# A change to a kernel

A Trainium2 kernel in raw Bass. Each change is traced through the code before it is run; then its result is given, and at the end why.

## The inputs

From the reference program:

~~~python
D_MODEL = 1024
BATCH = 1
SEQ = 256
DEPTH = 2
N_BRANCH = 4
MIX_W = D_MODEL // N_BRANCH
HEAD_DIM = 64
CONV_A_K = 31
NA_HEADS = MIX_W // HEAD_DIM
NA_ROWS = 8
NA_COLS = 16
GRID_W = 64
DIL_HEADS = MIX_W // HEAD_DIM
DIL_PAIRS = ((128, 1), (512, 4), (2048, 16))
SWA_Q_HEADS = MIX_W // HEAD_DIM
SWA_KV_HEADS = SWA_Q_HEADS // 2
SWA_WINDOW = 128
Q_BLOCK = 128
ROPE_THETA = 500000.0
ROPE_DIMS = HEAD_DIM // 4
D_FF = 2816
FFN_CONV_K = 3
EPS = 1e-6
NEG_INF = -1e30
IN_SIZES = (
    N_BRANCH * D_MODEL,
    2 * MIX_W,
    3 * NA_HEADS * HEAD_DIM,
    3 * DIL_HEADS * HEAD_DIM,
    SWA_Q_HEADS * HEAD_DIM,
    2 * SWA_KV_HEADS * HEAD_DIM,
)
N_IN = sum(IN_SIZES)
IN_SPLITS = [int(s) for s in np.cumsum(IN_SIZES)[:-1]]
DEPTH_2 = 1
CHUNK = 128
SSD_INNER = D_MODEL
SSD_HEADDIM = 64
SSD_HEADS = SSD_INNER // SSD_HEADDIM
SSD_GROUPS = 2
SSD_STATE = 128
SSD_CONV = 4
SSD_CONV_DIM = SSD_INNER + 2 * SSD_GROUPS * SSD_STATE
LRU_WIDTH = D_MODEL
LRU_BLOCKS = 4
def setup_inputs(seed=0):
    out = dict(first_inputs(seed))
    for name, value in second_inputs(seed + 1).items():
        if name != "x":
            out[name + "_2"] = value
    return out
def setup_inputs(seed=0):
    import zlib
    import numpy as np
    out = dict(_drawn_inputs(seed))
    spreads = {}
    factors = {'g_mix': 3.23,
     'gate_b': 8.0,
     'a_conv_b': 4.246,
     'a_ln_g': 3.628,
     'a_ln_b': 8.0,
     'na_qn': 8.0,
     'na_kn': 8.0,
     'na_rpb': 3.077,
     'dil_qn': 8.0,
     'dil_kn': 8.0,
     'swa_qn': 8.0,
     'swa_kn': 8.0,
     'swa_sink': 8.0,
     'ffn_conv_b': 4.457,
     'norm_mix_2': 3.556,
     'ssd_conv_b_2': 5.661,
     'ssd_norm_2': 29.068,
     'lru_conv_b_2': 8.386,
     'lru_b_a_2': 35.22,
     'lru_b_i_2': 50.322,
     'norm_ffn_2': 14.743,
     'ffn_conv_b_2': 21.062,
     'norm_final_2': 23.243,
     'ssd_d_2': 64.0}
    for name, (base, spread) in spreads.items():
        noise = np.random.default_rng([zlib.crc32(name.encode()), seed]).standard_normal(out[name].shape)
        drawn = base * np.exp(spread * noise) if base else spread * noise
        out[name] = __import__('jax').numpy.asarray(drawn.astype(out[name].dtype))
    for name, factor in factors.items():
        out[name] = (out[name] * factor).astype(out[name].dtype)
    return out
~~~

## The kernel

This version passes the check below. Parts that the changes do not touch are left out, as marked.

~~~python
from contextlib import ExitStack, contextmanager
import numpy as np
import concourse.bass as bass
from concourse import mybir
F32 = mybir.dt.float32
F32R = mybir.dt.float32r
ALU = mybir.AluOpType
ACT = mybir.ActivationFunctionType
AX = mybir.AxisListType.X
P = 128
T = 256
D = 1024
CH = D // P
# ... lines 14 to 16 left out
RING = 4
HD = 64
NG1 = 4
QKT = 11
VT = 5
TAPS = 31
# ... lines 23 to 34 left out
def columns(widths):
    at, out = 0, {}
# ... lines 37 to 40 left out
P1, NP1 = columns([("g_mix", CH), ("g_ffn", CH), ("gate_b", 4 * CH), ("conv_w", 2 * TAPS), ("conv_b", 2),
                   ("ln_g", 2), ("ln_b", 2), ("qk_g", QKT), ("sink", 4), ("ffn", 8 * FF1)])
SSD_T = 12
# ... lines 44 to 49 left out
P2, NP2 = columns([("g_mix", CH), ("g_ffn", CH), ("g_out", CH), ("ssd_conv", 5 * SSD_T), ("dt_bias", 1), ("a_log", 1),
# ... lines 51 to 58 left out
class Desk:
    def __init__(self, eng, name, per_trip, found):
        self.eng, self.name, self.per_trip, self.found = eng, name, per_trip, found
        self.n, self.loops, self.n_loops, self.last = {}, [], 0, None
# ... lines 63 to 69 left out
    def skip(self, sem, k=1, role="wait"):
        self.n[(sem.name, role)] = self.n.get((sem.name, role), 0) + k * STEP.get(sem.name, 1)
    def next(self, sem, k=1, role="wait"):
        self.skip(sem, k, role)
        return self.value(sem, role)
    def inc(self, sem, k=1):
        self.skip(sem, k, "made")
        self.last = sem
        return k * STEP.get(sem.name, 1)
    def made(self, sem, back=0):
        return self.value(sem, "made", back)
# ... lines 81 to 84 left out
        before = dict(self.n)
# ... lines 86 to 93 left out
def program(nc, t, per_trip, found, blocks=3):
    with ExitStack() as ctx:
        def sb(name, n, dt=F32):
            return ctx.enter_context(nc.sbuf_tensor(name, [P, n], dt))
        def signal(name, step=1):
            sem = ctx.enter_context(nc.semaphore(name))
            STEP[sem.name] = step
            return sem
        raw = [sb(f"raw{s}", D) for s in range(RING)]
        w_hi = [sb(f"w_hi{s}", D, F32R) for s in range(RING)]
        w_lo = [sb(f"w_lo{s}", D, F32R) for s in range(RING)]
        h_hi, h_lo = sb("h_hi", CH * T, F32R), sb("h_lo", CH * T, F32R)
# ... lines 106 to 112 stand in the diff
                           ("consts", NK1), ("bias", 4 * 2 * T)])
        A2, NA2 = columns([("xb", CH * T), ("r", CH * T), ("i", CH * T), ("qk", CH * T), ("xbc", SSD_T * T),
                           ("xdt", 2 * D), ("cb", GROUPS * W15), ("seg", 3 * W15), ("dt", 2 * T), ("tab", 4 * HEADS),
                           ("merged", CH * T), ("consts", NK2)])
        A2R, _ = columns([("v", 2 * D), ("y", CH * T), ("p", 2 * W15)])
        arena = sb("arena", max(NA1, NA2))
        rows, rstd = sb("rows", T), sb("rstd", T)
        small = sb("small", 64)
        pre = sb("pre", 4 * T)
        mixf = sb("mixf", 2 * T)
        prm = sb("prm", max(NP1, NP2))
        psum = ctx.enter_context(nc.psum_tensor("psum", [P, 8 * 512], F32))
        def a1(name, lo, n):
            return arena[:, A1[name] + lo:A1[name] + lo + n]
        def a2(name, lo, n, parts=P, table=A2):
            lo = lo + table[name]
            return arena[0:parts, lo:lo + n] if isinstance(lo, int) else arena[0:parts, bass.ds(lo, n)]
        def ar(name, lo, n, parts=P):
            return a2(name, lo, n, parts, A2R)
        def c2(name, lo, n, parts=P):
            return a2("consts", K2[name] + lo, n, parts)
        def p2(name, lo=0, n=1, parts=P):
            lo = lo + P2[name]
            return prm[0:parts, lo:lo + n] if isinstance(lo, int) else prm[0:parts, bass.ds(lo, n)]
        def seg(h):
            return a2("seg", h % 4 * W15, W15) if h % 4 < 3 else pre[:, 0:W15]
        def ck(name, lo, n, parts=P):
# ... lines 140 to 149 stand in the diff
        raw_full = [signal(f"raw_full{s}", 16) for s in range(RING)]
        hi_ready, lo_ready = signal("hi_ready"), signal("lo_ready")
        unit_done = signal("unit_done")
        slot_free = signal("slot_free")
        gate_free = signal("gate_free")
        x_in = [signal(f"x_in{q}", 16) for q in range(4)]
        loaded, consts1_full = signal("loaded", 16), signal("consts1_full", 16)
        params_full = signal("params_full", 16)
        bias_full = signal("bias_full", 16)
        init = signal("init")
        vec, act_own = signal("vec"), signal("act_own")
# ... lines 161 to 166 stand in the diff
        bc_ready, qn_ready, pm_ready, rope_ready = (signal(n) for n in ("bc_ready", "qn_ready", "pm_ready", "rope_ready"))
        conv_ready, mean_ready = signal("conv_ready"), signal("mean_ready")
        s_ready, s_free, negm_ready, exp_ready = (signal(n) for n in ("s_ready", "s_free", "negm_ready", "exp_ready"))
        p_ready, pt_ready, pts_ready, o_ready = (signal(n) for n in ("p_ready", "pt_ready", "pts_ready", "o_ready"))
        yhi_ready, ylo_ready = signal("yhi_ready"), signal("ylo_ready")
        gsig_ready, mixf_ready = signal("gsig_ready"), signal("mixf_ready")
# ... lines 173 to 179 left out
        silu_ready, cb_ready, cbm_ready, ea_ready = (signal(n) for n in ("silu_ready", "cb_ready", "cbm_ready", "ea_ready"))
        seg_bc, seg_ready, dec_ready, m_ready, yh_ready, ys_ready = (
            signal(n) for n in ("seg_bc", "seg_ready", "dec_ready", "m_ready", "yh_ready", "ys_ready"))
        pm2_ready, rot_ready = signal("pm2_ready"), signal("rot_ready")
        act_out, prod_ready, yhi2_ready, ylo2_ready = (signal(n) for n in ("act_out", "prod_ready", "yhi2_ready", "ylo2_ready"))
        v_ready, rs_ready, rp_ready, ry_ready, ryf_ready, rsq_ready = (
# ... lines 186 to 192 stand in the diff
        @block.sync
        def _(sp):
# ... lines 195 to 201 stand in the diff
            def load(index, s):
                sp.wait_ge(hi_ready, d.next(hi_ready))
                sp.wait_ge(lo_ready, d.next(lo_ready))
                sp.dma_start(raw[s][:, :], t["units"][bass.ds(index, 1)].rearrange("a p c -> p (a c)"))\
                    .then_inc(raw_full[s], d.inc(raw_full[s]))
            for s in range(RING):
                load(RING + s, s)
            sp.dma_start(arena[:, A1["consts"]:A1["consts"] + NK1], t["consts1"]).then_inc(consts1_full, d.inc(consts1_full))
            with d.loop(total_units // RING - 2) as i:
                for s in range(RING):
                    load(i * RING + (2 * RING + s), s)
# ... lines 213 to 221 stand in the diff
        def _(pool):
            d = Desk(pool, "pool", per_trip, found)
            def low(s):
# ... lines 225 to 235 left out
        def _(act):
            d = Desk(act, "act", per_trip, found)
            units_hi = [0]
            def high(n=1):
                for _ in range(n):
                    if not d.loops and d.n.get((hi_ready.name, "made"), 0) >= total_units:
                        return
                    s = units_hi[0] % RING
                    units_hi[0] += 1
# ... lines 245 to 265 stand in the diff
                    sc = a1("sc", (2 * (p % 2) + h) * 512, 512)
                    act.wait_ge(negm_ready, d.next(negm_ready))
                    c = 8 * h
                    for r in range(2):
                        last = act.activation(sc[:, r * T:(r + 1) * T], sc[:, r * T:(r + 1) * T], ACT.Exp,
                                              bias=small[:, c + 2 + r:c + 3 + r], accum_out=small[:, c + 4 + r:c + 5 + r])
                        if r == 0:
                            last.then_inc(act_own, d.inc(act_own))
                    if q_tile >= SWA_TILE:
                        last.then_inc(act_own, d.inc(act_own))
                        head = q_tile - SWA_TILE + 2 * h
                        last = act.activation(small[:, c + 6:c + 8], small[:, c + 2:c + 4], ACT.Exp,
                                              bias=prm[:, P1["sink"] + head:P1["sink"] + head + 1])
                    last.then_inc(exp_ready, d.inc(exp_ready))
            def outputs(p):
                for h in range(2):
                    act.wait_ge(pt_ready, d.next(pt_ready))
                    act.activation(a1("pts", h * 512, 512), bank(h), ACT.Copy).then_inc(pts_ready, d.inc(pts_ready))
                act.wait_ge(o_ready, d.next(o_ready))
                act.activation(chunk(y_hi, PIECES[p][4]), bank(0, 0, T), ACT.Copy)\
                    .then_inc(yhi_ready, d.inc(yhi_ready))
            d.skip(unit_done, RING)
            act.wait_ge(init, d.next(init))
            with d.loop(DEPTH) as layer:
                def load_params1():
# ... lines 291 to 297 stand in the diff
                d.skip(unit_done, 2)
                for k in range(2):
                    high()
# ... lines 301 to 310 left out
                act.wait_ge(stat_ready, d.next(stat_ready))
                act.activation(rows[0:2 * QKT, :], psum[0:2 * QKT, 0:T], ACT.Sqrt,
                                      bias=small[0:2 * QKT, 60:61]).then_inc(sd_ready, d.inc(sd_ready))
                for g in range(EARLY):
                    high()
                    act.wait_ge(unit_done, d.next(unit_done))
                    act.activation(a1("gates", g * T, T), slot((UNITS_BEFORE + g) % RING), ACT.Sigmoid,
                                   bias=prm[:, P1["gate_b"] + g:P1["gate_b"] + g + 1]).then_inc(gate_free, d.inc(gate_free))
                high()
                exps(0)
                act.wait_ge(hf_ready, d.next(hf_ready))
                act.activation(a1("sg", 0, 2 * T), a1("conv", 0, 2 * T), ACT.Square)\
                    .then_inc(sq_ready, d.inc(sq_ready))
                act.activation(small[:, 57:58], small[:, 60:61], ACT.Sqrt)
                high()
                act.wait_ge(stat_ready, d.next(stat_ready))
                act.activation(rows[:, :], bank(1, T, T), ACT.Sqrt, bias=small[:, 60:61])\
                    .then_inc(sd_ready, d.inc(sd_ready))
                act.activation(small[:, 61:62], small[:, 60:61], ACT.Silu)
                high(2)
                for k in range(2):
                    act.wait_ge(hf_ready, d.next(hf_ready))
                    act.activation(a1("sg", k * T, T), a1("conv", k * T, T), ACT.Silu,
                                          bias=prm[:, P1["ln_b"] + k:P1["ln_b"] + k + 1])\
                                              .then_inc(act_own, d.inc(act_own))
# ... lines 336 to 349 left out
                def feed_high(b):
                    act.wait_ge(mixf_ready, d.next(mixf_ready))
                    act.activation(chunk(f_hi, b), chunk(mixf, b), ACT.Copy).then_inc(fhi_ready, d.inc(fhi_ready))
                for c in range(CH):
                    high()
                    d.skip(unit_done)
                    if c >= 2:
                        high()
                        act.wait_ge(unit_done, d.next(unit_done))
                    feed_high(c % 2)
                    if c + EARLY // 4 < CH:
# ... lines 361 to 367 stand in the diff
                        act.wait_ge(unit_done, d.next(unit_done))
                        cols = P1["ffn"] + 4 * k
                        at = (lambda o: prm[:, bass.ds(j * 8 + (cols + o), 1)])
                        act.activation(pre[:, (2 * b + k) * T:(2 * b + k + 1) * T], slot(2 * b + k), ACT.Identity,
                                              scale=at(1), bias=at(3)).then_inc(pre_ready, d.inc(pre_ready))
# ... lines 373 to 402 left out
            def softplus_exp(n, parts):
                act.wait_ge(soft_in, d.next(soft_in))
                e = small[:, 16:16 + n] if n == CH else rows[0:parts, :]
                act.activation(e, e, ACT.Exp).then_inc(soft_exp, d.inc(soft_exp))
            def parts_high(buf, c, src):
                act.wait_ge(init, 1)
                act.activation(chunk(y_hi, buf * CH + c), src, ACT.Copy).then_inc(yhi2_ready, d.inc(yhi2_ready))
# ... lines 410 to 416 stand in the diff
                middle_tap(a2("xb", c * T, T), p2("lru_conv", c * 5 + 3), p2("lru_conv", c * 5 + 4))
                if c:
                    act.wait_ge(conv_done, d.next(conv_done))
                    parts_high(1, c - 1, a2("xb", (c - 1) * T, T))
            high()
            d.skip(unit_done, 1)
# ... lines 423 to 435 left out
            for b in range(4):
                for k in range(4):
# ... lines 438 to 441 left out
                    name, bias, c = (("r", "b_a"), ("i", "b_i"))[k // 2] + (2 * b + k % 2,)
# ... lines 443 to 448 left out
            for c in range(CH):
# ... lines 450 to 456 left out
                act.activation(a2("xb", c * T, T), a2("r", c * T, T), ACT.Exp, scale=small[:, 24 + c:25 + c])\
                    .then_inc(act_own, d.inc(act_own))
# ... lines 459 to 466 left out
            def gated_branch():
                with d.loop(CH // RING * 2) as _:
                    for k in range(2):
                        act.activation(chunk(pre, k), slot(take()), ACT.Sigmoid).then_inc(act_out, d.inc(act_out))
# ... lines 471 to 473 left out
            for c in range(CH + 2):
                if c < CH:
                    act.activation(chunk(pre, c % RING), slot(take()), ACT.Gelu_apprx_tanh).then_inc(act_out, d.inc(act_out))
# ... lines 477 to 487 left out
            for c in range(CH):
                act.activation(chunk(pre, (c + 2) % RING), slot(take()), ACT.Silu).then_inc(act_out, d.inc(act_out))
                if c:
                    act.wait_ge(prod_ready, d.next(prod_ready))
                    act.activation(a2("seg", (c - 1) % 4 * T, T), a2("xbc", (c - 1) * T, T), ACT.Square)\
                        .then_inc(sq_ready, d.inc(sq_ready))
            act.wait_ge(prod_ready, d.next(prod_ready))
            act.activation(a2("seg", (CH - 1) % 4 * T, T), a2("xbc", (CH - 1) * T, T), ACT.Square)\
                .then_inc(sq_ready, d.inc(sq_ready))
# ... lines 497 to 500 left out
            for h in range(RET_H):
                for c in (2 * h, 2 * h + 1):
                    act.activation(a2("xdt", c * T, T), slot(take()), ACT.Silu).then_inc(act_out, d.inc(act_out))
                if h == 0:
                    act.wait_ge(stat_ready, d.next(stat_ready))
                    act.activation(rows[:, :], bank(0, 0, T), ACT.Sqrt, bias=small[:, 60:61])\
                        .then_inc(sd_ready, d.inc(sd_ready))
                if h >= 2:
                    head_square(h - 2)
                if h in (1, 2):
                    for q in (2 * h - 2, 2 * h - 1):
                        act.wait_ge(hf_ready, d.next(hf_ready))
# ... lines 513 to 516 left out
            for c in range(CH):
# ... lines 518 to 522 left out
                act.activation(chunk(pre, c % 2), slot(s), ACT.Sigmoid).then_inc(act_out, d.inc(act_out))
# ... lines 524 to 526 left out
                for y in RET_PARTS[c]:
                    act.wait_ge(prod_ready, d.next(prod_ready))
                    act.activation(chunk(y_hi, y), ar("y", y * T, T), ACT.Copy).then_inc(yhi2_ready, d.inc(yhi2_ready))
            def merged_high(c):
                act.wait_ge(merged_ready, d.next(merged_ready))
                act.activation(chunk(y_hi, CH + c), a2("merged", c * T, T), ACT.Copy)\
                    .then_inc(yhi2_ready, d.inc(yhi2_ready))
            for c in range(CH):
                act.activation(chunk(pre, c % 2), slot(take()), ACT.Sigmoid).then_inc(act_out, d.inc(act_out))
                high()
                d.skip(unit_done)
                next_slot()
                if c:
                    merged_high(c - 1)
# ... lines 541 to 547 stand in the diff
                act.activation(chunk(pre, b), slot(s), ACT.Identity, scale=p2("ffn", j * 4 + 2), bias=p2("ffn", j * 4 + 3))\
                    .then_inc(pre_ready, d.inc(pre_ready))
                high()
                next_slot()
                act.wait_ge(cg_ready, d.next(cg_ready))
                act.activation(chunk(pre, b), chunk(pre, b), ACT.Gelu_apprx_tanh)\
# ... lines 554 to 565 left out
            for jj in range((FF2 - 2) % RING):
                ffn2(FF2 - (FF2 - 2) % RING + jj, jj % 2)
                if jj == 0:
                    high()
# ... lines 570 to 583 stand in the diff
            n_units, n_slots = [0], [0]
            def next_slot():
                s = n_slots[0] % RING
                n_slots[0] += 1
                return s
            def mm3(out, hi, lo, r_hi, r_lo, start, stop, **kw):
                pe.matmul(out, hi, r_hi, start=start, stop=False, **kw)
                pe.matmul(out, lo, r_hi, start=False, stop=False, **kw)
                return pe.matmul(out, hi, r_lo, start=False, stop=stop, **kw)
            def blocks_of(w, k):
                return w[:, k * P:(k + 1) * P]
# ... lines 595 to 610 left out
            def value_part(part):
# ... lines 612 to 615 left out
                for half in range(2):
                    for c in range(CH // 2):
                        lo = (part * (CH // 2) + c) * T + half * P
# ... lines 619 to 622 left out
            def value_unit():
# ... lines 624 to 626 left out
                for half in range(2):
                    for c in range(CH):
                        lo = c * T + half * P
                        last = mm3(o[:, half * P:(half + 1) * P], h_hi[:, lo:lo + P], h_lo[:, lo:lo + P],
                                   blocks_of(w_hi[s], c), blocks_of(w_lo[s], c), c == 0, c == CH - 1)
                last.then_inc(unit_done, d.inc(unit_done))
            def zero_acc():
# ... lines 634 to 662 stand in the diff
                    pe.wait_ge(s_free, d.next(s_free, 2))
                for h in range(2):
                    lo, hi = h * HD, (h + 1) * HD
                    for r in range(2):
                        at = A1["qk"] + q_tile * T + r * P
# ... lines 668 to 673 left out
            def attend(p):
# ... lines 675 to 686 left out
                for h in range(2):
                    pe.wait_ge(pts_ready, d.next(pts_ready))
                    for kc in range(2):
                        av = A1["v"] + kc * VT * P + v0 + h * step
                        last = pe.matmul(psum[h * HD:(h + 1) * HD, 0:T], arena[:, av:av + HD],
                                         a1("pts", h * 512 + kc * T, T), start=(kc == 0), stop=(kc == 1))
                last.then_inc(o_ready, d.inc(o_ready))
            pe.wait_ge(init, d.next(init))
# ... lines 695 to 702 stand in the diff
                with d.loop(2) as _:
                    for _ in range(RING):
                        linear_unit(h_hi, h_lo)
# ... lines 706 to 715 left out
                last.then_inc(stat_ready, d.inc(stat_ready))
# ... lines 717 to 750 left out
                pe.wait_ge(sq_ready, d.next(sq_ready))
                for k in range(2):
                    last = pe.matmul(bank(1, T, T), ones256, a1("sg", k * T, T), start=(k == 0), stop=(k == 1))
                last.then_inc(stat_ready, d.inc(stat_ready))
# ... lines 755 to 776 left out
                with d.loop((CH - 2) // 2) as _:
                    for b in range(2):
                        branch_unit()
# ... lines 780 to 786 stand in the diff
                    linear_unit(h_hi, h_lo)
                with d.loop((FF1 - 2) // RING) as _:
                    for jj in range(RING):
                        linear_unit(h_hi, h_lo)
                        linear_unit(h_hi, h_lo)
# ... lines 792 to 798 stand in the diff
            def linear_units(n, src_hi=h_hi, src_lo=h_lo):
                with d.loop(n // RING) as _:
                    for _ in range(RING):
# ... lines 802 to 805 left out
            y1_hi, y1_lo = y_hi[:, CH * T:2 * CH * T], y_lo[:, CH * T:2 * CH * T]
# ... lines 807 to 863 left out
            def ssd_heads(k):
# ... lines 865 to 867 left out
                for h in (2 * k, 2 * k + 1):
                    lo = h % 2 * HD
# ... lines 870 to 887 left out
            def ssd_stat(c):
                pe.wait_ge(sq_ready, d.next(sq_ready))
# ... lines 890 to 918 left out
            for h in range(RET_H):
                linear_unit(h_hi, h_lo)
                if h == 0:
                    ssd_stat(CH - 2)
                    ssd_stat(CH - 1).then_inc(stat_ready, d.inc(stat_ready))
# ... lines 924 to 944 left out
            with d.loop(3) as _:
                for _ in range(2):
                    linear_unit(h_hi, h_lo)
                    linear_unit(y1_hi, y1_lo)
            gated_branch()
            pe.wait_ge(rn_ready, d.next(rn_ready, RET_H))
            zero_acc()
# ... lines 952 to 964 stand in the diff
                linear_unit(h_hi, h_lo)
            with d.loop((FF2 - 2) // RING) as _:
                for jj in range(RING):
# ... lines 968 to 970 left out
            for jj in range((FF2 - 2) % RING):
                linear_unit(h_hi, h_lo)
                linear_unit(h_hi, h_lo)
# ... lines 974 to 1006 stand in the diff
                    .then_inc(flo_ready, d.inc(flo_ready))
            def conv_taps(first, n):
                with d.loop(n) as i:
                    for k in range(2):
                        dve.wait_ge(vec, d.made(vec, 1))
                        dve.scalar_tensor_tensor(a1("conv", k * T, T), arena[:, bass.ds(i + (A1["u"] + k * (T + TAPS - 1) + first), T)], prm[:, bass.ds(i + (P1["conv_w"] + k * TAPS + first), 1)], a1("conv", k * T, T), ALU.mult, ALU.add)\
# ... lines 1013 to 1028 left out
            def softmax_scores(p):
                q_tile = PIECES[p][0]
                for h in range(2):
                    sc = a1("sc", (2 * (p % 2) + h) * 512, 512)
                    c = 8 * h
                    if p < 2:
                        bias = a1("bias", (2 * p + h) * 512, 512)
                    else:
                        bias = ck("dil" if p < 4 else "swa", 0, 512)
# ... lines 1038 to 1051 left out
            def softmax_norm(p):
                q_tile = PIECES[p][0]
                for h in range(2):
# ... lines 1055 to 1061 left out
                    dve.reciprocal(small[:, c + 4:c + 6], small[:, c + 4:c + 6]).then_inc(vec, d.inc(vec))
# ... lines 1063 to 1066 left out
            def y_low(p):
                dve.wait_ge(yhi_ready, d.next(yhi_ready))
                cy = PIECES[p][4]
                dve.tensor_tensor(chunk(y_lo, cy), bank(0, 0, T), chunk(y_hi, cy).bitcast(F32), ALU.subtract)\
                    .then_inc(ylo_ready, d.inc(ylo_ready))
            dve.memset(zero[:, :].bitcast(F32), 0.0).then_inc(vec, d.inc(vec))
# ... lines 1073 to 1082 stand in the diff
                gate_tiles[0] = EARLY
                norm(P1["g_mix"], new_params=True)
                for k in range(2):
                    dve.wait_ge(sg_ready, d.next(sg_ready))
                    lo = k * (T + TAPS - 1) + TAPS // 2
                    dve.tensor_tensor(a1("u", lo, T), slot(k), a1("sg", k * T, T), ALU.mult)\
# ... lines 1089 to 1111 left out
                dve.wait_ge(sd_ready, d.next(sd_ready))
                dve.reciprocal(rstd[0:2 * QKT, :], rows[0:2 * QKT, :]).then_inc(qr_ready, d.inc(qr_ready))
                conv_taps(QKT + VT, 6)
                def normalise(j):
                    if j % 2 == 0:
                        dve.wait_ge(bc_ready, d.next(bc_ready))
                    dve.scalar_tensor_tensor(a1("qk", j * T, T), a1("qk", j * T, T), prm[:, P1["qk_g"] + j:P1["qk_g"] + j + 1], bank(j % 8 // 2, j % 2 * T, T), ALU.mult, ALU.mult)\
                        .then_inc(qn_ready, d.inc(qn_ready))
# ... lines 1120 to 1146 left out
                for k in range(2):
                    dve.tensor_tensor(a1("conv", k * T, T), a1("conv", k * T, T), bank(1, 0, T), ALU.subtract)\
                        .then_inc(hf_ready if k else vec, d.inc(hf_ready if k else vec))
                softmax_norm(0)
                gates(2)
                dve.wait_ge(sd_ready, d.next(sd_ready))
                dve.reciprocal(rstd[:, :], rows[:, :]).then_inc(vec, d.inc(vec))
                dve.wait_ge(d.last, d.made(d.last))
                for k in range(2):
                    dve.scalar_tensor_tensor(a1("conv", k * T, T), a1("conv", k * T, T), prm[:, P1["ln_g"] + k:P1["ln_g"] + k + 1], rstd[:, :], ALU.mult, ALU.mult)\
                        .then_inc(hf_ready, d.inc(hf_ready))
# ... lines 1158 to 1172 left out
                def mix(c, b):
# ... lines 1174 to 1181 left out
                    half = a1("sc", 4 * T, 2 * T)
# ... lines 1183 to 1195 left out
                def ffn(j, b):
                    at = (lambda k, o: prm[:, bass.ds(j * 8 + (P1["ffn"] + 4 * k + o), 1)])
                    buf = [pre[:, (2 * b + k) * T:(2 * b + k + 1) * T] for k in range(2)]
# ... lines 1199 to 1228 left out
            def shifted_taps(dst, s, name, c, per, taps, final):
                dve.wait_ge(pre_ready, d.next(pre_ready))
                for k in range(1, taps):
                    if k > 1:
                        dve.wait_ge(d.last, d.made(d.last))
                    dve.scalar_tensor_tensor(dst[:, k:T], slot(s)[:, 0:T - k], p2(name, c * per + (taps - 1 - k)), dst[:, k:T], ALU.mult, ALU.add)\
                        .then_inc(final if k == taps - 1 else vec, d.inc(final if k == taps - 1 else vec))
            def release(k=1):
                dve.wait_ge(slot_free, d.made(slot_free))
                dve.memset(small[:, 59:60], 0.0).then_inc(slot_free, d.inc(slot_free, k))
            def softplus_start(src, work):
                e, s, q = work
                dve.scalar_tensor_tensor(e, src, -1.0, src, ALU.mult, ALU.min).then_inc(soft_in, d.inc(soft_in))
                dve.tensor_scalar(src, src, 0.0, None, ALU.max).then_inc(vec, d.inc(vec))
                dve.wait_ge(soft_exp, d.next(soft_exp))
                dve.tensor_scalar(s, e, 2.0, None, ALU.add).then_inc(vec, d.inc(vec))
                dve.wait_ge(d.last, d.made(d.last))
                dve.reciprocal(s, s).then_inc(vec, d.inc(vec))
# ... lines 1247 to 1250 left out
            def softplus_end(dst, src, work):
# ... lines 1252 to 1254 left out
                for k in range(15, 1, -2):
                    dve.wait_ge(d.last, d.made(d.last))
                    dve.scalar_tensor_tensor(e, e, 1.0 / k, q, ALU.add, ALU.mult).then_inc(vec, d.inc(vec))
                dve.wait_ge(d.last, d.made(d.last))
                dve.scalar_tensor_tensor(e, e, 1.0, s, ALU.add, ALU.mult).then_inc(vec, d.inc(vec))
                dve.wait_ge(d.last, d.made(d.last))
                dve.scalar_tensor_tensor(dst, e, 2.0, src, ALU.mult, ALU.add).then_inc(vec, d.inc(vec))
# ... lines 1262 to 1266 left out
            dve.tensor_scalar(small[:, 40:48], p2("lam", 0, CH), -1.0, None, ALU.mult).then_inc(vec, d.inc(vec))
# ... lines 1268 to 1272 left out
            dve.tensor_scalar(small[:, 32:40], small[:, 24:32], 8.0, None, ALU.mult).then_inc(vec, d.inc(vec))
# ... lines 1274 to 1326 left out
            for n in range(4):
                dve.wait_ge(xt_ready, d.next(xt_ready))
                for half in range(2):
                    src = bank([1, 2, 3, 0][n]).rearrange("p (c s h f) -> p s c h f", c=2, s=2, h=2)[:, half]
                    out = a2("xdt", half * D + n * T, T).rearrange("p (c h f) -> p c h f", c=2, h=2)
                    dts = a2("tab", half * HEADS + 4 * n, 4).rearrange("p (c h f) -> p c h f", c=2, h=2)
                    dve.tensor_tensor(out, src, dts.to_broadcast([P, 2, 2, HD]), ALU.mult)\
                        .then_inc(xdt_ready if half else vec, d.inc(xdt_ready if half else vec))
# ... lines 1335 to 1368 left out
            for k in range(CH + 2):
# ... lines 1370 to 1374 left out
                if k < CH:
                    dve.wait_ge(seg_bc, d.next(seg_bc))
                    for e in range(2):
                        h = 2 * k + e
                        for half in range(2):
                            dve.tensor_scalar(seg(h)[:, half * T:half * T + T - half * P], bank(k % 2, e * T + half * P, T - half * P), a2("tab", (2 + half) * HEADS + h, 1), 0.0, ALU.subtract, ALU.min)\
                                .then_inc(seg_ready if half else vec, d.inc(seg_ready if half else vec))
# ... lines 1382 to 1410 left out
            for h in range(RET_H):
# ... lines 1412 to 1420 left out
                if h == 0:
                    dve.wait_ge(sd_ready, d.next(sd_ready))
                    dve.reciprocal(rstd[:, :], rows[:, :]).then_inc(vec, d.inc(vec))
                    dve.wait_ge(d.last, d.made(d.last))
                    for c in range(CH):
                        dve.scalar_tensor_tensor(a2("xbc", c * T, T), a2("xbc", c * T, T), p2("ssd_g", c), rstd[:, :], ALU.mult, ALU.mult)\
                            .then_inc(hf_ready if c % 2 else vec, d.inc(hf_ready if c % 2 else vec))
# ... lines 1428 to 1434 left out
            dve.reciprocal(rstd[0:RET_H, :], rows[0:RET_H, :]).then_inc(rrow_ready, d.inc(rrow_ready))
            def gated_pair(c, final):
# ... lines 1437 to 1442 left out
                dve.tensor_tensor(a2("merged", c * T, T), a2("merged", c * T, T), chunk(mixf, c % 2), ALU.add)\
                    .then_inc(merged_ready if final else vec, d.inc(merged_ready if final else vec))
# ... lines 1445 to 1476 left out
            with d.loop((FF2 - 2) // RING) as i:
                for jj in range(RING):
                    ffn2(i * RING + (2 + jj), jj % 2)
                    d.skip(unit_done)
            for jj in range((FF2 - 2) % RING):
                ffn2(FF2 - (FF2 - 2) % RING + jj, jj % 2)
# ... lines 1483 to 1494 stand in the diff
    common[:, K0["ident"]:K0["ident"] + P] = np.eye(P)
    common[:, K0["ones"]:K0["ones"] + P] = 1.0 / D
    common[:, K0["ones256"]:K0["ones256"] + P] = 1.0 / 256
    k1 = np.zeros((P, NK1), np.float32)
    part = np.arange(P)
# ... lines 1500 to 1541 left out
def block1_layout(a):
    units, params, bias = [], [], []
# ... lines 1544 to 1589 left out
def constants2():
    k = np.zeros((P, NK2), np.float32)
    part, q = np.arange(P), np.arange(T)
# ... lines 1593 to 1662 left out
~~~

## The check

Each version is built for the chip and then run in the instruction-level simulator with its race detector on. The run must end, and the outputs must be finite and agree with the reference within bounds. A version can fail by a data race, a semaphore race, a deadlock, NaN or inf, wrong values, a read of memory that it has not written, or a refusal by the build. The simulator fills memory that was never written with NaN and refuses most reads of bytes that still belong to an earlier tile. The race detector takes semaphore waits and drains, with what follows from them, as order. Queue order serves between TensorE's matmuls and transposes, except in the row-tile case below; on another engine it does not order a compute instruction's write after an earlier compute instruction's read, whatever the distance. It also counts as data races, when nothing orders them, two engines on one PSUM bank and 32-partition quadrant, reads included; two matmuls from different row tiles of one tiling mode into one bank and quadrant; and two Pool instructions in which different Q7 cores both read or both write the same 16 partitions, the cores being counted from each operand's start partition. A wait on an engine's compute instruction covers its earlier compute instructions. Most reads of SBUF or PSUM bytes last written under another tensor's name are refused, padding included.

## Change 1, to the kernel above

~~~diff
--- before.py
+++ after.py
@@ -106,7 +106,7 @@
         y_hi, y_lo = sb("y_hi", 2 * CH * T, F32R), sb("y_lo", 2 * CH * T, F32R)
         f_hi, f_lo = sb("f_hi", 2 * T, F32R), sb("f_lo", 2 * T, F32R)
         zero = sb("zero", T, F32R)
-        x = sb("x", CH * T)
+        x = sb("x", 2 * D)
         common = sb("common", NK0)
         A1, NA1 = columns([("gates", 4 * CH * T), ("qk", QKT * T), ("v", 2 * VT * P), ("u", 2 * (T + TAPS - 1)),
                            ("conv", 2 * T), ("sg", 2 * T), ("sc", 4 * 2 * T), ("pts", 2 * 2 * T),
@@ -140,10 +140,11 @@
             return arena[0:parts, A1["consts"] + K1[name] + lo:A1["consts"] + K1[name] + lo + n]
         def bank(b, lo=0, n=512):
             return psum[:, b * 512 + lo:b * 512 + lo + n]
+        def tok(buf, half, lo=0, n=D):
+            return buf[:, half * D + lo:half * D + lo + n]
         def slot(s):
             return bank(4 + s, 0, T)
-        def acc(f):
-            return psum[:, f * T:(f + 1) * T]
+        result = arena[:, 2 * CH * T:3 * CH * T]
         ident, ones, ones256 = (common[:, K0[n]:K0[n] + P] for n in ("ident", "ones", "ones256"))
         def chunk(buf, c, n=1):
             return buf[:, c * T:(c + n) * T] if isinstance(c, int) else buf[:, bass.ds(c * T, n * T)]
@@ -161,6 +162,7 @@
         gate_done = signal("gate_done")
         acc_done = signal("acc_done")
         x_ready, sq_ready, stat_ready = signal("x_ready"), signal("sq_ready"), signal("stat_ready")
+        turned_in, rstd_ready, xn_ready, turned = (signal(n) for n in ("turned_in", "rstd_ready", "xn_ready", "turned"))
         sd_ready, hf_ready = signal("sd_ready"), signal("hf_ready")
         hhi_ready, hlo_ready = signal("hhi_ready"), signal("hlo_ready")
         sg_ready, qsq_ready, qr_ready = signal("sg_ready"), signal("qsq_ready"), signal("qr_ready")
@@ -186,7 +188,7 @@
             signal(n) for n in ("v_ready", "rs_ready", "rp_ready", "ry_ready", "ryf_ready", "rsq_ready"))
         rstat_ready, rsd_ready, rrow_ready, rbc_ready, rn_ready = (
             signal(n) for n in ("rstat_ready", "rsd_ready", "rrow_ready", "rbc_ready", "rn_ready"))
-        merged_ready, result_ready = signal("merged_ready"), signal("result_ready")
+        merged_ready, result_dve, result_act = signal("merged_ready"), signal("result_dve"), signal("result_act")
         stored = signal("stored", 16)
         total_units = t["units"].shape[0]
         block = ctx.enter_context(nc.Block())
@@ -195,7 +197,7 @@
             d = Desk(sp, "sp", per_trip, found)
             sp.dma_start(common[:, :], t["common"]).then_inc(loaded, d.inc(loaded))
             for q in range(4):
-                sp.dma_start(chunk(x, 2 * q, 2).rearrange("p (c t) -> p c t", c=2),
+                sp.dma_start(chunk(pre if q < 2 else arena, 2 * (q % 2), 2).rearrange("p (c t) -> p c t", c=2),
                              t["x"].rearrange("(c p) t -> p c t", p=P)[:, 2 * q:2 * q + 2, :]).then_inc(x_in[q], d.inc(x_in[q]))
             for s in range(RING):
                 sp.dma_start(raw[s][:, :], t["units"][s]).then_inc(raw_full[s], d.inc(raw_full[s]))
@@ -213,9 +215,10 @@
             for u in range(total_units - total_units % RING, total_units):
                 load(u, u % RING)
             for q in range(4):
-                sp.wait_ge(result_ready, d.next(result_ready, 2))
+                done = result_act if q % 2 else result_dve
+                sp.wait_ge(done, d.next(done))
                 sp.dma_start(t["out"].rearrange("(c p) t -> p c t", p=P)[:, 2 * q:2 * q + 2, :],
-                                    chunk(arena, 2 * q, 2).rearrange("p (c t) -> p c t", c=2))\
+                                    chunk(result, 2 * q, 2).rearrange("p (c t) -> p c t", c=2))\
                                         .then_inc(stored, d.inc(stored))
             sp.wait_ge(stored, d.made(stored))
         @block.gpsimd
@@ -245,21 +248,32 @@
                     act.wait_ge(raw_full[s], d.next(raw_full[s]))
                     act.wait_ge(unit_done, d.next(unit_done, 1, "slot"))
                     act.activation(w_hi[s][:, :], raw[s][:, :], ACT.Copy).then_inc(hi_ready, d.inc(hi_ready))
-            def norm(load, ahead=0):
+            def normalise(load, ahead=0):
                 act.activation(small[:, 57:58], small[:, 60:61], ACT.Sqrt)
+                for half in range(2):
+                    act.wait_ge(x_ready, d.next(x_ready, 2))
+                    act.activation(tok(arena, 2), tok(x, half), ACT.Square, accum_out=small[:, half:half + 1])\
+                        .then_inc(act_own, d.inc(act_own))
+                    act.wait_ge(d.last, d.made(d.last))
+                    act.activation(small[:, 2 + half:3 + half], small[:, half:half + 1], ACT.Sqrt,
+                                   scale=1.0 / D, bias=small[:, 60:61]).then_inc(sd_ready, d.inc(sd_ready))
+                    if half == 0:
+                        load()
+                for half in range(2):
+                    act.wait_ge(rstd_ready, d.next(rstd_ready))
+                    for g in range(2):
+                        act.activation(tok(arena, half, g * 512, 512), tok(x, half, g * 512, 512), ACT.Copy,
+                                       scale=small[:, 4 + half:5 + half]).then_inc(xn_ready, d.inc(xn_ready))
+                high(ahead)
+            def norm(load, gain, ahead=0, new_params=False):
+                normalise(load, ahead)
+                if new_params:
+                    act.wait_ge(params_full, d.next(params_full))
                 for q in range(4):
-                    act.wait_ge(x_ready, d.next(x_ready))
-                    act.activation(chunk(arena, 2 * q, 2), chunk(x, 2 * q, 2), ACT.Square)\
-                        .then_inc(sq_ready, d.inc(sq_ready))
-                load()
-                act.wait_ge(stat_ready, d.next(stat_ready))
-                act.activation(rows[:, :], bank(0, 0, T), ACT.Sqrt, bias=small[:, 60:61])\
-                    .then_inc(sd_ready, d.inc(sd_ready))
-                high(ahead)
-                for q in range(4):
-                    act.wait_ge(hf_ready, d.next(hf_ready))
-                    act.activation(chunk(h_hi, 2 * q, 2), chunk(arena, 2 * q, 2), ACT.Copy)\
-                        .then_inc(hhi_ready, d.inc(hhi_ready))
+                    act.wait_ge(turned, d.next(turned))
+                    for c in (2 * q, 2 * q + 1):
+                        last = act.activation(chunk(h_hi, c), bank(q, c % 2 * T, T), ACT.Copy, scale=prm[:, gain + c:gain + c + 1])
+                    last.then_inc(hhi_ready, d.inc(hhi_ready))
             def exps(p):
                 q_tile = PIECES[p][0]
                 for h in range(2):
@@ -291,7 +305,7 @@
                     act.dma_start(prm[:, :], t["params1"][bass.ds(layer, 1)].rearrange("a p c -> p (a c)"))\
                         .then_inc(params_full, d.inc(params_full))
                     high()
-                norm(load_params1, RING - 2)
+                norm(load_params1, P1["g_mix"], RING - 2, True)
                 act.dma_start(a1("bias", 0, 4 * 2 * T), t["bias1"][bass.ds(layer, 1)].rearrange("a p c -> p (a c)"))\
                     .then_inc(bias_full, d.inc(bias_full))
                 high(2)
@@ -361,7 +375,7 @@
                         gate_sigmoid(c + EARLY // 4)
                 high(2)
                 d.skip(unit_done, 2)
-                norm(lambda: None)
+                norm(lambda: None, P1["g_ffn"])
                 def ffn_act(j, b):
                     for k in range(2):
                         high()
@@ -410,7 +424,7 @@
             def load_params2():
                 act.dma_start(prm[:, 0:NP2], t["params2"]).then_inc(params_full, d.inc(params_full))
                 high()
-            norm(load_params2, RING - 2)
+            norm(load_params2, P2["g_mix"], RING - 2, True)
             act.dma_start(a2("consts", 0, NK2), t["consts2"]).then_inc(consts2_full, d.inc(consts2_full))
             softplus_exp(CH, P)
             for c in range(CH):
@@ -541,7 +555,7 @@
             merged_high(CH - 1)
             high(CH)
             d.skip(unit_done, CH)
-            norm(lambda: None)
+            norm(lambda: None, P2["g_ffn"])
             def ffn2(j, b):
                 s = take()
                 act.wait_ge(init, 1)
@@ -570,14 +584,12 @@
                 d.skip(unit_done)
                 act.wait_ge(unit_done, d.next(unit_done))
                 feed_high(jj % 2)
-            act.activation(small[:, 57:58], small[:, 60:61], ACT.Sqrt)
-            for q in range(4):
-                act.wait_ge(x_ready, d.next(x_ready))
-                act.activation(chunk(arena, 2 * q, 2), chunk(x, 2 * q, 2), ACT.Square)\
-                    .then_inc(sq_ready, d.inc(sq_ready))
-            act.wait_ge(stat_ready, d.next(stat_ready))
-            act.activation(rows[:, :], bank(0, 0, T), ACT.Sqrt, bias=small[:, 60:61])\
-                .then_inc(sd_ready, d.inc(sd_ready))
+            normalise(lambda: None)
+            for q in (1, 3):
+                act.wait_ge(turned, d.next(turned, 2))
+                for c in (2 * q, 2 * q + 1):
+                    last = act.activation(chunk(result, c), bank(q, c % 2 * T, T), ACT.Copy, scale=p2("g_out", c))
+                last.then_inc(result_act, d.inc(result_act))
         @block.tensor
         def _(pe):
             d = Desk(pe, "pe", per_trip, found)
@@ -634,29 +646,37 @@
                 for b in range(4):
                     for k in range(2):
                         pe.matmul(bank(b, k * T, T), zero[:, 0:P], zero[:, :], start=(k == 0), stop=(k == 1), skip_group_check=True)
+            def token_rows(s, hi, lo, c, final):
+                for half in range(2):
+                    at = c * T + half * P
+                    for g in range(2):
+                        last = mm3(bank(2 * half + g), hi[:, at:at + P], lo[:, at:at + P],
+                                   w_hi[s][:, g * 512:(g + 1) * 512], w_lo[s][:, g * 512:(g + 1) * 512],
+                                   False, g == 1 and half == 1, skip_group_check=True)
+                        if final and 2 * half + g < 3:
+                            last.then_inc(acc_done, d.inc(acc_done))
+                return last
             def acc_unit(b, pads=0, final=False):
                 s = unit()
                 pe.wait_ge(flo_ready, d.next(flo_ready))
-                for f in range(CH):
-                    last = mm3(acc(f), blocks_of(w_hi[s], f), blocks_of(w_lo[s], f), chunk(f_hi, b), chunk(f_lo, b),
-                               False, f == CH - 1, skip_group_check=True)
-                    if final and f in (1, 3, 5):
-                        last.then_inc(acc_done, d.inc(acc_done))
+                last = token_rows(s, f_hi, f_lo, b, final)
                 d.skip(lo_ready, pads)
                 n_units[0] += pads
                 last.then_inc(unit_done, d.inc(unit_done, 1 + pads))
             def keep_warm(n):
                 with d.loop(n // 8) as _:
                     for _ in range(8):
-                        pe.matmul(bank(1, 0, T), zero[:, 0:P], zero[:, :], start=True, stop=True)
-            def norm_stats(warm=48):
-                for q in range(4):
-                    pe.wait_ge(sq_ready, d.next(sq_ready))
-                    for c in (2 * q, 2 * q + 1):
-                        last = pe.matmul(bank(0, 0, T), ones, chunk(arena, c), start=(c == 0), stop=(c == CH - 1))
-                last.then_inc(stat_ready, d.inc(stat_ready))
+                        pe.matmul(bank(7, 0, T), zero[:, 0:P], zero[:, :], start=True, stop=True)
+            def turn_norm(warm=24):
                 if warm:
                     keep_warm(warm)
+                for half in range(2):
+                    for c in range(CH):
+                        if c % 4 == 0:
+                            pe.wait_ge(xn_ready, d.next(xn_ready))
+                        last = pe.transpose(bank(c // 2, c % 2 * T + half * P, P), tok(arena, half, c * P, P), ident)
+                        if half and c % 2:
+                            last.then_inc(turned, d.inc(turned))
             def scores(p):
                 q_tile, k_tile = PIECES[p][:2]
                 if p:
@@ -695,8 +715,16 @@
             keep_warm(16)
             pe.wait_ge(loaded, d.next(loaded))
             pe.sem_inc(unit_done, RING)
+            for c in range(CH):
+                if c % 2 == 0:
+                    pe.wait_ge(x_in[c // 2], d.next(x_in[c // 2]))
+                for half in range(2):
+                    src = pre if c < 4 else arena
+                    last = pe.transpose(bank(2 * half + c // 4, c % 4 * P, P),
+                                        src[:, c % 4 * T + half * P:c % 4 * T + (half + 1) * P], ident)
+            last.then_inc(turned_in, d.inc(turned_in))
             with d.loop(DEPTH) as _:
-                norm_stats()
+                turn_norm()
                 linear_unit(h_hi, h_lo, hlo_ready)
                 for _ in range(3):
                     linear_unit(h_hi, h_lo)
@@ -780,7 +808,7 @@
                         acc_unit(b)
                 acc_unit(0)
                 acc_unit(1, final=True)
-                norm_stats()
+                turn_norm()
                 linear_unit(h_hi, h_lo, hlo_ready)
                 zero_acc()
                 for _ in range(3):
@@ -792,7 +820,7 @@
                         acc_unit(jj % 2)
                 acc_unit(0)
                 acc_unit(1, PAD1, final=True)
-            norm_stats()
+            turn_norm()
             linear_unit(h_hi, h_lo, hlo_ready)
             for _ in range(3):
                 linear_unit(h_hi, h_lo)
@@ -952,13 +980,8 @@
             for c in range(CH):
                 s = unit()
                 pe.wait_ge(ylo2_ready, d.next(ylo2_ready))
-                for f in range(CH):
-                    last = mm3(acc(f), blocks_of(w_hi[s], f), blocks_of(w_lo[s], f), chunk(y1_hi, c), chunk(y1_lo, c),
-                               False, f == CH - 1, skip_group_check=True)
-                    if c == CH - 1 and f in (1, 3, 5):
-                        last.then_inc(acc_done, d.inc(acc_done))
-                last.then_inc(unit_done, d.inc(unit_done))
-            norm_stats()
+                token_rows(s, y1_hi, y1_lo, c, c == CH - 1).then_inc(unit_done, d.inc(unit_done))
+            turn_norm()
             linear_unit(h_hi, h_lo, hlo_ready)
             zero_acc()
             for _ in range(3):
@@ -974,33 +997,33 @@
                 acc_unit(jj % 2)
             acc_unit(0)
             acc_unit(1, final=True)
-            norm_stats(0)
+            turn_norm(0)
         @block.vector
         def _(dve):
             d = Desk(dve, "dve", per_trip, found)
+            def inverse_root():
+                for half in range(2):
+                    dve.wait_ge(sd_ready, d.next(sd_ready))
+                    dve.reciprocal(small[:, 4 + half:5 + half], small[:, 2 + half:3 + half])\
+                        .then_inc(rstd_ready, d.inc(rstd_ready))
             def norm(gain, new_params=False):
-                dve.wait_ge(sd_ready, d.next(sd_ready))
-                dve.reciprocal(rstd[:, :], rows[:, :]).then_inc(vec, d.inc(vec))
+                inverse_root()
                 if new_params:
                     dve.wait_ge(params_full, d.next(params_full))
-                dve.wait_ge(d.last, d.made(d.last))
-                for q in range(6):
-                    if q < 4:
-                        for c in (2 * q, 2 * q + 1):
-                            dve.scalar_tensor_tensor(chunk(arena, c), chunk(x, c), prm[:, gain + c:gain + c + 1], rstd[:, :], ALU.mult, ALU.mult)\
-                                .then_inc(hf_ready if c % 2 else vec, d.inc(hf_ready if c % 2 else vec))
-                    if q >= 2:
-                        dve.wait_ge(hhi_ready, d.next(hhi_ready))
-                        dve.tensor_tensor(chunk(h_lo, 2 * q - 4, 2), chunk(arena, 2 * q - 4, 2), chunk(h_hi, 2 * q - 4, 2).bitcast(F32), ALU.subtract)\
-                            .then_inc(hlo_ready, d.inc(hlo_ready))
+                for q in range(4):
+                    dve.wait_ge(hhi_ready, d.next(hhi_ready))
+                    for c in (2 * q, 2 * q + 1):
+                        last = dve.scalar_tensor_tensor(chunk(h_lo, c), bank(q, c % 2 * T, T), prm[:, gain + c:gain + c + 1], chunk(h_hi, c).bitcast(F32), ALU.mult, ALU.subtract)
+                    last.then_inc(hlo_ready, d.inc(hlo_ready))
+                d.skip(turned, 4)
             def residual():
                 for q in range(4):
                     if q < 3:
                         dve.wait_ge(acc_done, d.next(acc_done))
                     else:
                         dve.wait_ge(unit_done, d.next(unit_done))
-                    dve.tensor_tensor(chunk(x, 2 * q, 2), chunk(x, 2 * q, 2), bank(q), ALU.add)\
-                        .then_inc(x_ready, d.inc(x_ready))
+                    part = tok(x, q // 2, q % 2 * 512, 512)
+                    dve.tensor_tensor(part, part, bank(q), ALU.add).then_inc(x_ready, d.inc(x_ready))
             def feed_low(b):
                 dve.wait_ge(fhi_ready, d.next(fhi_ready))
                 dve.tensor_tensor(chunk(f_lo, b), chunk(mixf, b), chunk(f_hi, b).bitcast(F32), ALU.subtract)\
@@ -1073,10 +1096,9 @@
             dve.memset(a1("u", 0, 2 * (T + TAPS - 1)), 0.0).then_inc(vec, d.inc(vec))
             dve.memset(small[:, 60:61], EPS).then_inc(init, d.inc(init))
             dve.sem_inc(slot_free, RING)
+            dve.wait_ge(turned_in, d.next(turned_in))
             for q in range(4):
-                dve.wait_ge(x_in[q], d.next(x_in[q]))
-                dve.sem_inc(x_ready, 1)
-            d.skip(x_ready, 4, "made")
+                dve.tensor_copy(tok(x, q // 2, q % 2 * 512, 512), bank(q)).then_inc(x_ready, d.inc(x_ready))
             d.skip(slot_free, RING, "made")
             d.skip(unit_done, RING)
             with d.loop(DEPTH) as _:
@@ -1483,12 +1505,12 @@
                 d.skip(unit_done)
             d.skip(unit_done)
             residual()
-            dve.wait_ge(sd_ready, d.next(sd_ready))
-            dve.reciprocal(rstd[:, :], rows[:, :]).then_inc(vec, d.inc(vec))
-            dve.wait_ge(d.last, d.made(d.last))
-            for c in range(CH):
-                dve.scalar_tensor_tensor(chunk(arena, c), chunk(x, c), p2("g_out", c), rstd[:, :], ALU.mult, ALU.mult)\
-                    .then_inc(result_ready, d.inc(result_ready))
+            inverse_root()
+            for q in (0, 2):
+                dve.wait_ge(turned, d.next(turned, 1 + q // 2))
+                for c in (2 * q, 2 * q + 1):
+                    last = dve.tensor_scalar(chunk(result, c), bank(q, c % 2 * T, T), p2("g_out", c), None, ALU.mult)
+                last.then_inc(result_dve, d.inc(result_dve))
 def constants():
     q = np.arange(T)
     common = np.zeros((P, NK0), np.float32)
~~~

### Trace

1. Hunks in order.
   - `x` stays 2048 columns (`2 * D`), now token-major: `tok(x, half)`.
   - `tok` and `result` (arena 4096..6143) are added; `acc` goes.
   - New semaphores: `turned_in`, `rstd_ready`, `xn_ready`, `turned`, `result_dve`, `result_act`.
   - SP: input goes to `pre` (q 0,1) and arena 0..1023 (q 2,3); the stores wait on the split result semaphores.
   - ACT: `normalise`/`norm` use small 0..5, arena 0..3071, banks 0-3 and `prm`; four call sites change; new tail.
   - PE: `token_rows`, `acc_unit`, `keep_warm` to bank 7, `turn_norm`, opening transposes.
   - DVE: `inverse_root`, `norm`, `residual`, opening copies, tail.

2. Input layout. `pre` has 4*T = 1024 columns, so chunks 0..3 fit; arena takes chunks 4..7 at 0..1023. PE reads `src[:, c % 4 * T + half * P ...]`. For c=0, half 0, that is pre 0..127 to bank 0 column 0. For c=5, half 1, it is arena 384..511 to bank 3 column 128. Each load is preceded by its wait: x_in[c//2] at even c, both before c and c+1. `ident` is covered by `loaded`. The `u` memset starts at 8192 + 2816 + 1280 = 12288, and consts lie beyond it, so neither touches arena 0..1023. DVE waits `turned_in`, then copies bank q to `tok(x, q // 2, q % 2 * 512, 512)`: bank 2*half+g holds tokens of that half and features from 512g. The layouts agree. fp32 in and fp32 PSUM out suits a transpose.

3. Accumulation layout. The old code used `blocks_of(w_hi[s], f)` as the stationary operand, so weight column f*128+j is output feature f*128+j and partitions are input features. The new stationary operand is `hi[:, at:at + P]` (features by 128 tokens), the moving one 512 weight columns. The output is tokens by 512 features, one full bank. The three mm3 products remain hi·hi, lo·hi and hi·lo with roles swapped. For b=1, half=1, `at` = 384, inside 512. For y1, c=7 and half=1 give 1920..2047, inside 2048.

4. Do the bits in PSUM still serve? `zero_acc` writes each bank with `start=(k == 0)` on 0..255 and start=False on 256..511, where the bits were just cleared; both halves become zero with bits set. `token_rows` uses start=False and adds over 512 columns. Stop is set only on bank 3's last product, and the removed code likewise had stop only at f=7 with skip_group_check. The later transposes begin fresh groups in banks 0-2, as the removed bank 0 statistics group did after an unstopped bank 0. Closed.

5. `acc_done` counts: 2*half+g = 0,1,2 gives three increments, and the fourth product carries `unit_done`. `residual` waits three times on `acc_done`, then on `unit_done`, in bank order 0..3. DVE on bank 0 overlaps PE on bank 1 only.

6. ACT `normalise`. x_ready rises by 4 per norm, and ACT waits +2 and +4. The half 0 Square writes arena 2048..3071 and small 0; ACT waits `act_own`, then the Sqrt reads small 0 with scale 1/D and bias EPS into small 2. The half 1 Square rewrites arena 2048..3071, and the same wait orders the two writes. `load()` between them sets `d.last`, but the half 1 Square resets it to act_own before the next wait. DVE makes small 4 and 5 after sd_ready +1 and +2. ACT scales by `rstd_ready` +1 and +2. xn_ready rises by 4.

7. Does the earlier `load()` overwrite `prm` under a reader? It follows x_ready +2. DVE's FFN taps precede `residual` on DVE, and ACT's `scale=at(1)` reads were consumed through `pre_ready` before those taps. Waiting on DVE's residual increment covers both. The residual halves still pending read only x and PSUM. Its `high()` waits at most for the acc unit before the final one, which needs nothing more from ACT. No cycle.

8. The new ACT read of `prm` as gain needs the DMA landed: `if new_params: act.wait_ge(params_full, d.next(params_full))` is present for both g_mix norms, with one wait per load. For g_ffn the same parameters stand. An ACT wait on params_full in an unprinted line would alter the count; none is printed.

9. `turn_norm`. Could transposes overwrite banks 0-3 while DVE's residual reads them? The first xn_ready follows rstd_ready, which DVE raises after all four residual adds; a wait covers earlier instructions, so the banks are free. PE waits xn_ready at c=0 and c=4 of each half: four waits against four increments. Half 0 c=0..3 needs features 0..511, which is the g=0 copy. `turned` rises at half 1, odd c: c=1 bank 0, c=3 bank 1, c=5 bank 2, c=7 bank 3. Both halves of both chunks of that bank are then written, and PE moves to the next bank.

10. Bank sharing afterwards. ACT reads bank q after `turned`, then raises hhi_ready; DVE reads bank q while ACT is on q+1. PE returns to banks 0-3 only after `linear_unit(h_hi, h_lo, hlo_ready)`, which waits for DVE's h_lo. hlo_ready and hhi_ready keep four increments per norm. DVE's `d.skip(turned, 4)` matches ACT's four waits.

11. Bank 7 under `keep_warm` is slot 3. Could an ACT or DVE read of slot 3 still run? `turn_norm` has no wait before it, so the cover must come from the preceding acc unit. After FFN1 the last slots 2 and 3 feed `pre_ready`, the taps, then fhi and flo_ready, which acc_unit(1) waits for. After the branches, the last mix needs every gate and precedes its flo_ready. After the merged part, the last ylo2_ready follows all gated slot reads. FFN2 ends with `turn_norm(0)`. The opening has no prior slot reader. Keeping bank 1 would have met the residual read of bank 1; bank 7 avoids that.

12. Arena overlap. In A1, 0..3071 lies in gates (8192 columns), whose readers precede the residual. In A2 it is xb and r, with v and y of A2R over them; the last merged part and the residual follow their readers. Later writers of gates or xb on ACT come after `turned`, which covers both the copies and PE's reads; the squares were waited on through act_own.

13. Small columns 0..5 are shared with softmax (c=0). DVE's own read of small 2:4 is followed by rstd_ready, xn_ready, turned, hhi_ready and DVE's wait, so later DVE writes are ordered. Columns 24..48 and 60 are not written by the new code. Any unprinted long-lived use of columns 0..5 in block 2 cannot be judged.

14. `norm` arithmetic. h_hi = round(turned × gain), with gain per feature on partitions; h_lo = the same product minus h_hi. One PSUM and one SBUF tensor input on DVE is legal. The Trainium skill on ScalarE gives scale as an immediate or a `[128,1]` pointer operand, so `ACT.Copy` with a per-partition scale has the operand it needs; whether the builder treats Copy specially is not printed.

15. Tail. ACT waits turned +2 for bank 1 and +4 for bank 3. DVE waits +1 for bank 0 and `1 + q // 2` = 2 more, +3, for bank 2. Results go to arena 4096..6143, clear of PE's operand 0..2047. SP takes dve 1, act 1, dve 2, act 2 for q=0..3, each raised after both chunks. The old `i` and `p` readers are long finished.

16. `rows` and `rstd` are no longer fully written by the first norm. Printed reads use `rows[0:2 * QKT]`, `rows[0:RET_H]`, `rows[0:parts]` in `softplus_exp`, or whole rows just written by ACT; an unprinted wider read cannot be ruled out, but none shows.

17. Weighing: no count, layout or bank conflict fails. The riskiest new access is the warm-up write to bank 7, closed by `pe.wait_ge(flo_ready, d.next(flo_ready))` in the preceding final acc unit. Next is the transposes over banks 0-3, closed by the xn_ready wait. The forecast is a pass.

Verdict before the run: it passes the check (chance of passing: 85 in 100).

### Result

The version passed the check. It also gave the right result on a Trainium2 chip.

## Why change 1 passed

A near version failed with a data race:

~~~text
PsumBankConflict: PSUM bank conflict (core 0): PE WRITE(psum) and the earlier DVE READ(psum) both use PSUM bank 0, partitions 0-31, and nothing orders them: the earlier instruction is DVE instruction #1409 and engine PE is only synchronized with DVE instructions through #1406.
[cut]
~~~

From that version to this one:

~~~diff
--- before.py
+++ after.py
@@ -1016,4 +1016,5 @@
                         last = dve.scalar_tensor_tensor(chunk(h_lo, c), bank(q, c % 2 * T, T), prm[:, gain + c:gain + c + 1], chunk(h_hi, c).bitcast(F32), ALU.mult, ALU.subtract)
                     last.then_inc(hlo_ready, d.inc(hlo_ready))
+                d.skip(turned, 4)
             def residual():
                 for q in range(4):
~~~

The easiest place to break is the count that DVE keeps for `turned`. In the final norm DVE waits for the turned banks directly, through `dve.wait_ge(turned, d.next(turned, 1 + q // 2))`; in the earlier norms it reads them only after `hhi_ready`. In the six earlier norms (2 × 2 in the loop, 2 after it) DVE never waits on `turned`, though PE raises it four times in each. The line `d.skip(turned, 4)` in `norm` adds those 24 to DVE's count, so the final waits ask for 25 and 27.

The near version lacks only that line. By the code its final waits ask for 1 and 3, long since met. After `inverse_root()` DVE can then read bank 0 before PE's last transposes write it. The message shows exactly this form: PE's write to bank 0 comes after DVE read #1409, and PE is synchronized with DVE only through #1406. The pair is likely the tail's `tensor_scalar` on `bank(q, c % 2 * T, T)` and a transpose of `turn_norm(0)`; #1406 is likely the tail's first `rstd_ready` reciprocal, which reaches PE through ACT and `xn_ready`.

The deciding rule comes from the code: `Desk` counts per engine, so increments that an engine does not wait for must be counted, by `d.skip` or in the count given to `d.next`, if that engine waits on the same semaphore later. The message and the Trainium skill's PSUM page agree that two engines on one bank and quadrant must be ordered.

The trace in hindsight. The forecast was right. Steps 10 and 15 decide it together: step 10 matches `d.skip(turned, 4)` with ACT's four waits, and step 15 counts +1 and +3, which hold only on top of the skipped 24. Step 17 ranked bank 7 and the transposes as riskiest and did not name this count. Step 5 is false in "DVE on bank 0 overlaps PE on bank 1 only": after the first `acc_done` nothing holds PE, so it may be on bank 1, 2 or 3; bank 0 is still finished. Step 10 is too narrow in the same way: nothing holds ACT at bank q+1 while DVE reads bank q, though ACT is already past bank q. Step 17 names only `flo_ready` as the cover for bank 7; after the merged part it is `ylo2_ready`, as step 11 says. Steps 7, 8, 11, 12, 13 and 16 rested partly on left-out lines. The pass settles for the checker the doubts on columns 0..5, on wider reads of `rows`, and on `ACT.Copy` with a pointer scale; the chip's right result supports the last too.

To carry over. When a change makes an engine wait on a shared counting semaphore only in a last phase, count every earlier increment and check that the engine's own tally skips them; a target that those earlier increments already meet passes at once and orders nothing in that last phase.
